# A change to a kernel

A Trainium2 kernel in raw Bass. Each change is traced through the code before it is run; then its result is given, and at the end why.

## The inputs

From the reference program:

~~~python
D_MODEL = 1024
BATCH = 1
SEQ = 256
DEPTH = 2
N_MEM = 256
EPS = 1e-6
MOBA_HEADS = 8
MOBA_HEAD_DIM = 64
MOBA_BLOCK = 256
MOBA_TOPK = 3
MOBA_Q_CHUNK = 64
A_WIDTH = MOBA_HEADS * MOBA_HEAD_DIM
POOL_WINDOWS = (2, 4, 8, 16)
POOL_GROUP = 128
POOL_WIDTH = POOL_GROUP * len(POOL_WINDOWS)
EV_IN = 3 * A_WIDTH + POOL_WIDTH
EV_MIX = A_WIDTH + POOL_WIDTH
SGU_GROUPS = 4
SGU_GROUP = 128
SGU_CHUNK = 128
SGU_WIDTH = SGU_GROUPS * SGU_GROUP
DN_HEADS = 4
DN_HEAD_DIM = 128
DN_WIDTH = DN_HEADS * DN_HEAD_DIM
DN_CONV = 4
DN_CHUNK = 64
OD_SPLITS = [2 * SGU_WIDTH, 2 * SGU_WIDTH + 3 * DN_WIDTH,
             2 * SGU_WIDTH + 4 * DN_WIDTH, 2 * SGU_WIDTH + 4 * DN_WIDTH + DN_HEADS]
OD_IN = 2 * SGU_WIDTH + 4 * DN_WIDTH + 2 * DN_HEADS
OD_MIX = SGU_WIDTH + DN_WIDTH
XATTN_HEADS = 4
XATTN_HEAD_DIM = D_MODEL // XATTN_HEADS
D_FF = 256 * ((8 * D_MODEL // 3 + 255) // 256)
FFN_CONV = 3
N_EVEN = (DEPTH + 1) // 2
N_ODD = DEPTH // 2
RET_HEADS = 4
RET_DK = 256
NSA_HD = 64
def setup_inputs(seed=0):
    out = dict(first_inputs(seed))
    for name, value in second_inputs(seed + 1).items():
        if name != "x":
            out[name + "_2"] = value
    return out
def setup_inputs(seed=0):
    import zlib
    import numpy as np
    out = dict(_drawn_inputs(seed))
    spreads = {}
    factors = {'mem_norm': 8.0,
     'norm_xattn': 8.0,
     'sgu_ln_g': 8.0,
     'sgu_ln_b': 8.0,
     'sgu_b': 6.03,
     'dn_norm_g': 6.533,
     'norm_mix_g_2': 5.153,
     'cmp_pos_k_2': 8.0,
     'cmp_pos_v_2': 8.0,
     'norm_ffn_g_2': 5.214,
     'norm_final_g_2': 5.466}
    for name, (base, spread) in spreads.items():
        noise = np.random.default_rng([zlib.crc32(name.encode()), seed]).standard_normal(out[name].shape)
        drawn = base * np.exp(spread * noise) if base else spread * noise
        out[name] = __import__('jax').numpy.asarray(drawn.astype(out[name].dtype))
    for name, factor in factors.items():
        out[name] = (out[name] * factor).astype(out[name].dtype)
    return out
~~~

## The kernel

This version passes the check below. Parts that the changes do not touch are left out, as marked.

~~~python
from contextlib import ExitStack
import math
import numpy as np
import concourse.bass as bass
from concourse import mybir
F32 = mybir.dt.float32
F32R = mybir.dt.float32r
ALU = mybir.AluOpType
ACT = mybir.ActivationFunctionType
AX = mybir.AxisListType
P = 128
SEQ = 256
TT = SEQ // P
# ... lines 14 to 27 left out
RET_HEADS, RET_DV = 4, 512
# ... lines 29 to 35 left out
assert N_CMP == CMP_SHIFT + CMP_SEEN
# ... lines 37 to 41 left out
HIDDEN_AT = 8384
# ... lines 43 to 54 left out
def constants():
# ... lines 56 to 63 left out
    dec = np.zeros((P, RET_HEADS, 384), np.float64)
    for h in range(RET_HEADS):
        lg = math.log(1.0 - 2.0 ** (-5.0 - h))
        for lo, hi, k0, q0 in ((0, 256, 0, 0), (256, 384, 128, 128)):
            diff = (q0 + np.arange(hi - lo))[None, :] - (k0 + i)[:, None]
            dec[:, h, lo:hi] = np.where(diff >= 0, np.exp(np.maximum(diff, 0) * lg), 0.0) / 16.0
    c["decay"] = dec.reshape(P, -1)
    pool = np.zeros((P, 4, TT, SEQ), np.float64)
    for g, w in enumerate(POOL_WINDOWS):
# ... lines 73 to 119 left out
assert ROWS["norm_mix"][0] == 0 and N_ROWS <= 512
class Banks:
    def __init__(self, full, empty):
        self.full, self.empty = full, empty
        self.used = [0] * len(full)
        self.uses = {}
    def take(self, pe, key, b):
        n = self.used[b]
        assert key not in self.uses, key
        self.uses[key] = (b, n)
# ... lines 130 to 132 left out
    def wait_full(self, eng, key):
        b, n = self.uses[key]
        eng.wait_ge(self.full[b], n + 1)
    def wait_emptied(self, eng, key):
        b, n = self.uses[key]
        eng.wait_ge(self.empty[b], n + 1)
class Steps:
    def __init__(self, sem, names):
        self.sem, self.names, self.marked = sem, names, 0
    def mark(self, name):
        assert self.names[self.marked % len(self.names)] == name, (name, self.names[self.marked % len(self.names)])
        self.marked += 1
        return self.sem, 1
    def after(self, name, i=0):
        return self.sem, i * len(self.names) + self.names.index(name) + 1
def build(nc, I, consts, out):
    ctx = ExitStack()
    with ctx:
        def sb(name, shape, dtype=F32):
            return ctx.enter_context(nc.sbuf_tensor(name, shape, dtype))
        def sem(name):
            return ctx.enter_context(nc.semaphore(name))
        ring = sb("ring", [P, RING, UNIT])
        h = sb("h", [P, TT, D])
        xnT = sb("xnT", [P, KT, SEQ])
        x_pair = sb("x_pair", [P, KT, 2, SEQ], F32R)
        x_hi, x_lo = x_pair[:, :, 0, :], x_pair[:, :, 1, :]
# ... lines 160 to 165 stand in the diff
        vecs = sb("vecs", [P, N_ROWS_PAD])
        cmpbias = sb("cmpbias", [P, TT, N_CMP, NSA_HEADS])
        rel = sb("rel", [BUCKETS + 1, NSA_HEADS])
        sums = sb("sums", [P, 6, 2])
        nmax = sb("nmax", [P, 6, 2])
        coef = sb("coef", [P, 6, 2])
        rstd = sb("rstd", [P, 2])
# ... lines 173 to 184 left out
        wba = sb("wba", [P, KT * 8 + 32])
        sel = sb("sel", [P, 96])
        dn_row = sb("dn_row", [P, 2, 4])
        dn_g = sb("dn_g", [P, P])
        sb("line_rest", [P, 8])
# ... lines 190 to 195 stand in the diff
            v = region[:, off:off + n]
            if len(shape) == 2:
                v = v.rearrange("p (a b) -> p a b", a=shape[0])
            if len(shape) == 3:
                v = v.rearrange("p (a b c) -> p a b c", a=shape[0], b=shape[1])
# ... lines 201 to 223 left out
        mem_parts = hidden[:, 1, 0:2 * KT, :]
# ... lines 225 to 228 left out
        f_hi, f_lo = hidden[:, 0, :, :], hidden[:, 1, :, :]
        o = HIDDEN_AT + 2 * FF_TILES * SEQ
# ... lines 231 to 234 left out
        assert o <= REGION, o
# ... lines 236 to 249 left out
        assert o <= REGION, o
# ... lines 251 to 256 left out
        CHUNKS = [np.s_[j * DN_CHUNK:(j + 1) * DN_CHUNK] for j in range(2)]
        d_zu, d_zv, d_lng, d_lnb = E[:, 0:2, :], E[:, 2:4, :], E[:, 4, :], E[:, 5, :]
        d_ws, d_wsT = (PT[:, j * 512:(j + 1) * 512].rearrange("p (a b) -> p a b", a=4) for j in range(2))
        bias, o = at(0, NSA_HEADS, 384)
        c_decay, o = at(o, RET_HEADS, 384)
        c_cos, o = at(o, SEQ)
        c_sin, o = at(o, SEQ)
        c_cmp, o = at(o, TT, N_CMP)
        c_fold, o = at(o, 32)
        assert o <= HIDDEN_AT
        a2 = HIDDEN_AT
# ... lines 268 to 275 stand in the diff
        n_ks, o = at(o, NSA_GROUPS, SEQ)
        n_kw, o = at(o, NSA_GROUPS, SEQ)
        n_vs, o = at(o, TT, NSA_GROUPS, NSA_HD)
        n_vw, o = at(o, TT, NSA_GROUPS, NSA_HD)
        n_kc, o = at(o, NSA_GROUPS, 32)
# ... lines 281 to 287 left out
        assert o <= REGION, o
        parts = hidden[:, :, :, :].rearrange("p a b c -> p (a b c)")[:, 0:32 * SEQ].rearrange("p (k n) -> p k n", n=SEQ)
        rt_lo, rt_hi = parts[:, 0:16, :], parts[:, 16:32, :]
        n_x = [E[:, 2 + j, :].rearrange("p (l c) -> p l c", l=16) for j in range(2)]
        n_hid = [E[:, j, 0:256] for j in range(2)]
        n_csT = E[:, 4, :]
        g_hi, g_lo = f_hi, f_lo
        assert a2 <= HIDDEN_AT
        o = HIDDEN_AT + 2 * FF_TILES * SEQ
# ... lines 297 to 305 left out
        onehot = [E[:, 0, :], E[:, 1, :]]
# ... lines 307 to 311 left out
        bank = [ctx.enter_context(nc.psum_tensor(f"bank{b}", [P, 512], F32)) for b in range(8)]
        full = [sem(f"bank_full{b}") for b in range(8)]
        empty = [sem(f"bank_empty{b}") for b in range(8)]
        landed = [[sem(f"half{j}_landed{s}") for j in range(2)] for s in range(RING)]
        w_hi_ready = sem("w_hi_ready")
        w_lo_ready = sem("w_lo_ready")
        piece_started = sem("piece_started")
# ... lines 319 to 324 stand in the diff
        first_rows = sem("first_rows")
        nothing_ready = sem("nothing_ready")
        first_quarter = sem("first_quarter")
        final_square = sem("final_square")
        out_done = sem("out_done")
# ... lines 330 to 366 left out
        gn_out = sem("gn_out")
# ... lines 368 to 389 left out
        def ffn_units(lst, tag, w_up, w_down):
            for j in range(FF_UNITS):
                unit(lst, f"{tag}up{j}", [
                    (lambda s, n=n: column_half(s, n), w_up[:, c:c + 256].rearrange("(k p) n -> p k n", p=P))
                    for n, c in enumerate((j * 256, D_FF + j * 256))])
            for j in range(DOWN_UNITS):
                rows(lst, f"{tag}down{j}", w_down, j * 512, min(4, FF_TILES - 4 * j))
        for L in range(2):
            if L == 0:
                for j, n in enumerate("qkvp"):
# ... lines 400 to 414 left out
        assert len(units) % RING == 0
        for i in range(2):
# ... lines 417 to 421 left out
            for j in range(4):
                cols(units, f"{L}vr{j}", w, V_R + j * 512, 512)
            for j in range(4):
                cols(units, f"{L}gr{j}", w, G_R + j * 512, 512)
# ... lines 426 to 457 left out
        index = {name: n for n, name in enumerate(order)}
        landed_at, transfers = {}, [[0, 0] for _ in range(RING)]
        for n, (name, halves) in enumerate(units):
            for j, loads in enumerate(halves):
# ... lines 462 to 466 left out
        BY_TOKENS = {"ev", "ep", "ozu", "ozv", "odg"} | {f"{L}{n}{j}" for L in (0, 1) for n in ("mix", "xo") for j in range(2)} \
            | {f"{L}xkv{j}" for L in (0, 1) for j in (2, 3)} | {f"{L}{n}{j}" for L in (2, 3) for n in ("vr", "gr") for j in range(4)} \
# ... lines 469 to 483 left out
        for name in order:
            if name in SPLIT:
                assert n_pieces % HELD == 0
# ... lines 487 to 544 left out
        B = Banks(full, empty)
        sgu_pool = Steps(sgu, ["rstd"])
# ... lines 547 to 597 left out
        def _(pe):
# ... lines 599 to 670 left out
            def split_token_major(name, x_hi, x_lo, key=None, second_half=None, after=None, made=None):
# ... lines 672 to 675 left out
                for k in range(KT):
# ... lines 677 to 686 left out
                    for t in range(TT):
                        hi, lo = x_hi[:, k, t * P:(t + 1) * P], x_lo[:, k, t * P:(t + 1) * P]
# ... lines 689 to 698 left out
            def last_by_tokens(tag, name, u, x_hi, x_lo, b0):
                n_last = pieces(name)
                assert n_last == HELD
                for t in range(TT):
                    for p in range(n_last):
# ... lines 704 to 706 left out
                        hi, lo = x_hi[:, kt, t * P:(t + 1) * P], x_lo[:, kt, t * P:(t + 1) * P]
# ... lines 708 to 718 left out
            def rows_projection(tag, n_units, x_hi, x_lo, tiles, ready, before_last=None):
                b0 = 2 * (index[f"{tag}0"] % 2)
                for u in range(n_units):
# ... lines 722 to 726 left out
                    for p in range(pieces(name)):
# ... lines 728 to 736 left out
                        for t in range(TT):
                            b = (b0 + 2 * n) % 4 + t
                            hi, lo = x_hi[:, kt, t * P:(t + 1) * P], x_lo[:, kt, t * P:(t + 1) * P]
# ... lines 740 to 998 left out
            def turn_sums():
# ... lines 1000 to 1006 left out
                for j, c in enumerate((c_cum, c_total, c_chunk0, c_chunk1)):
# ... lines 1008 to 1056 left out
            def block_products(out, t, left, right=None):
                for a in range(4):
                    for r in CHUNKS:
                        moving = ident[r, r] if right is None else right[r, 4 * t + a, :]
                        m = mm(out[r, a * DN_CHUNK:(a + 1) * DN_CHUNK], left[r, 4 * t + a, :], moving, start=True, stop=True)
# ... lines 1062 to 1118 left out
            for name, b, left in (("kv", 7, d_kd), ("o2", 6, d_QK)):
                B.take(pe, (name, 0), b)
                for a in range(4):
                    m = mm(bank[b][:, a * P:(a + 1) * P], left[0:DN_CHUNK, a, :], d_u[0:DN_CHUNK, a, :], start=True, stop=True)
# ... lines 1123 to 1160 left out
            for i in range(2):
# ... lines 1162 to 1164 left out
                channel_major(f"{L}qr1", x_parts)
                for j in range(2):
                    channel_major(f"{L}kr{j}", x_parts)
                spread_rstd(key)
                for j in range(4):
# ... lines 1170 to 1176 stand in the diff
                            m = mm(bank[b][:, lo:hi], r_kT[:, 2 * a + j, k0:k0 + P], r_qT[:, 2 * a + j, q0:SEQ],
                                   start=j == 0, stop=j == 1)
                    m.then_inc(full[b], 1)
                def turn_retention(a):
                    for t in range(TT):
                        pe.wait_ge(gn_out, i * 8 + (2 * a + t + 1))
# ... lines 1183 to 1187 left out
                for a in range(RET_HEADS):
                    token_major(f"{L}gr{a}", x_parts)
                    B.wait_emptied(pe, ("rs", L, a))
                    for t in range(TT):
                        B.wait_emptied(pe, (f"{L}vr{a}", "t", t))
# ... lines 1193 to 1200 stand in the diff
                token_major(f"{L}ma0", x_parts)
                turn_retention(RET_HEADS - 1)
                token_major(f"{L}ma1", x_parts)
                def ready(u):
                    for t in range(TT):
# ... lines 1206 to 1263 left out
                def early_heads():
# ... lines 1265 to 1272 left out
                    for t in range(TT):
                        b = B.uses[(f"{L}vv", "t", t)][0]
# ... lines 1275 to 1295 left out
        def _(sp):
# ... lines 1297 to 1307 left out
            def load_table():
                for j, name in enumerate(("bucket", "bucket_rev")):
# ... lines 1310 to 1312 left out
            def load_constants():
# ... lines 1314 to 1325 left out
                assert CONST_LOADS == 16
            for n, (name, halves) in enumerate(units):
# ... lines 1328 to 1331 left out
                for j, loads in enumerate(halves):
# ... lines 1333 to 1348 left out
        def _(pool):
# ... lines 1350 to 1355 left out
            def reciprocal_rms(key):
                pool.wait_ge(ms_ready, RMS.index(key) + 1)
                if key in ("out0", "out1"):
                    t = int(key[-1])
                    tt(rstd[:, t:t + 1], ms[:, t:t + 1], half[:, 0:1], ALU.pow).then_inc(rstd_ready, 1)
                elif key == "mem":
                    tt(rstd2[:, :], ms2[:, :], half[:, 0:2], ALU.pow).then_inc(rstd_ready, 1)
                elif key == "2m":
                    tt(rstd2[:, :], ms2[:, :], half[:, 0:2], ALU.pow)
                    pool.drain()
                    tt(rstd[:, :], rstd[:, :], rstd2[:, :], ALU.mult).then_inc(rstd_ready, 1)
                else:
                    tt(rstd[:, :], ms[:, :], half[:, 0:2], ALU.pow).then_inc(rstd_ready, 1)
            def remainders(*names, first=0, end=None):
                for name in names:
                    for p in range(first, end or pieces(name)):
                        pool.wait_ge(w_hi_ready, first_piece[name] + (p + 1))
                        src, view = piece_of(name, index[name] % RING, p)
                        tt(view(w_lo), src, view(w_hi), ALU.subtract).then_inc(w_lo_ready, 1)
# ... lines 1375 to 1405 left out
            tt(mv[:, 0:2, 1], mv[:, 0:2, 1], half[:, 0:2], ALU.pow).then_inc(*sgu_pool.mark("rstd"))
# ... lines 1407 to 1436 left out
            for i in range(2):
# ... lines 1438 to 1448 left out
                for a, following in enumerate((f"{L}gr1", f"{L}gr2", f"{L}gr3", f"{L}ma0")):
                    remainders(following, end=HELD - 1)
                    pool.wait_ge(gn_var, i * RET_HEADS + a + 1)
# ... lines 1452 to 1464 left out
        def _(act):
            A = nc.scalar.activation
            def copy(o, i_, **kw):
                return A(o, i_, ACT.Copy, **kw)
            def round_weights(name, first=0, end=None, read=None):
# ... lines 1470 to 1473 left out
                for p in range(first, end or pieces(name)):
# ... lines 1475 to 1485 left out
                    copy(view(w_hi), src).then_inc(w_hi_ready, 1)
# ... lines 1487 to 1492 left out
            def high_x(key, ks):
                z, g = NORMS.index(key), gains(key)
                for k in ks:
                    half_key, src = turned_bank(key, k)
                    B.wait_full(act, half_key)
                    copy(x_hi[:, k, :], src, scale=g(k)).then_inc(x_hi_ready, 1)
            def high_mix(L, ks):
                for k in ks:
                    B.wait_full(act, ("mixT2", L, k))
                    copy(x_hi[:, k, :], bank[4 + k % 4][:, 0:SEQ]).then_inc(mixed_hi_ready, 1)
# ... lines 1503 to 1526 left out
            def probabilities(pair):
                for par in range(2):
                    B.wait_full(act, (pair.key, "T", par))
                    copy(turned[:, pair.pt0 + par, :], bank[6 * par][:, 0:384]).then_inc(empty[6 * par], 1)
# ... lines 1531 to 1546 left out
            def probabilities_cross(hd):
                B.wait_full(act, (hd.key, "T"))
                b = B.uses[(hd.key, "T")][0]
                copy(turned_cross[:, hd.at % 2, :], bank[b][:, :]).then_inc(empty[b], 1)
            def evacuate(key, dst, **kw):
                b = B.uses[key][0]
                B.wait_full(act, key)
                n = int(np.prod(dst.shape[1:]))
                src = bank[b][:, 0:n]
                if len(dst.shape) == 3:
                    src = src.rearrange("p (a b) -> p a b", a=dst.shape[1])
                f = kw.pop("func", ACT.Copy)
                A(dst, src, f, **kw).then_inc(empty[b], 1)
# ... lines 1560 to 1588 left out
            copy(xs_table, bank[4][0:NSA_HEADS, 0:3 * P]).then_inc(empty[4], 1)
# ... lines 1590 to 1598 left out
            def cross(L):
                round_weights(f"{L}xkv0")
                for j in range(2):
                    round_weights(f"{L}xkv{j + 1}")
                    high_x(f"{L}x", range(4 * j, 4 * j + 4))
                    for q in range(2):
                        evacuate((f"{L}xkv{j}", q), x_kT[:, 4 * j + 2 * q:4 * j + 2 * q + 2, :])
                for j in range(2):
                    round_weights(f"{L}xkv3" if j == 0 else f"{L}xq0")
                    for t in range(TT):
                        evacuate((f"{L}xkv{j + 2}", "t", t), x_v[:, t, j * 512:(j + 1) * 512])
# ... lines 1610 to 1613 left out
            def ffn_conv(L):
                first_unit(f"{L}up0", f"{L}f")
                r0 = ROWS["ffn_conv"][0] + L * 3 * 2 * FF_TILES + 2 * 2 * FF_TILES
                def last_tap(j, q):
                    n = L * FF_UNITS + j
                    key = (f"{L}up{j}", q)
                    b = B.uses[key][0]
# ... lines 1621 to 1623 left out
                    for c in range(2):
                        row = r0 + q * FF_TILES + 2 * j + c
                        m = copy(f_y[j % 2][:, 2 * q + c, :], bank[b][:, c * SEQ:(c + 1) * SEQ], scale=vecs[:, row:row + 1])
                    m.then_inc(ff_in, 1)
                def silu(j):
                    act.wait_ge(ff_conv, L * FF_UNITS + j + 1)
                    A(bank[4 + j % 2][:, :], f_y[j % 2][:, 0:2, :].rearrange("p a b -> p (a b)"), ACT.Silu).then_inc(ff_act, 1)
# ... lines 1631 to 1670 left out
            def last_tap(j):
                act.wait_ge(*DV.after(f"scaled{j}"))
                for c in range(4 * j, 4 * j + 4):
                    b = B.uses[(("odq", "odk", "odv")[j], c % 4 // 2)][0]
                    m = copy(d_cv[:, c, :], bank[b][:, c % 2 * SEQ:(c % 2 + 1) * SEQ], scale=vecs[:, r_conv + c:r_conv + c + 1])
                m.then_inc(*DA.mark(f"tap{j}"))
            def silu(j):
                act.wait_ge(*DV.after(f"conv{j}"))
                v = d_cv[:, 4 * j:4 * j + 4, :]
                A(v, v, ACT.Silu).then_inc(*DA.mark(f"silu{j}"))
            def gelu(n, dst):
                for t in range(TT):
                    evacuate((f"o{n}", "t", t), dst[:, t, :], func=ACT.Gelu_apprx_tanh, scale=rstd[:, t:t + 1])
# ... lines 1684 to 1688 left out
            evacuate("baT", d_baT)
            last_tap(1)
            B.wait_full(act, "ba")
            for t in range(TT):
                m = A(small[:, 5, 4 * t:4 * t + 4], bank[4][:, 8 * t:8 * t + 4], ACT.Sigmoid, scale=rstd[:, t:t + 1])
# ... lines 1694 to 1700 left out
            A(small[:, 2, :], small[:, 1, :], ACT.Exp, scale=-1.0)
# ... lines 1702 to 1706 left out
            evacuate("ssT", d_ssT)
# ... lines 1708 to 1710 left out
            copy(small[:, 6:8, :].rearrange("p a b -> p (a b)"), bank[5][:, 0:16])
# ... lines 1712 to 1727 left out
            for c in range(8):
                m = A(d_A[:, c, :], d_A[:, c, :], ACT.Exp, bias=small[:, 14, c:c + 1], scale=-1.0)
# ... lines 1730 to 1737 left out
            for t in range(TT):
                evacuate(("odg", "t", t), d_gate[:, t, :], func=ACT.Silu, scale=rstd[:, t:t + 1])
            def high_dmix(ks):
                for k in ks:
                    B.wait_full(act, ("dmixT", k))
                    b = B.uses[("dmixT", k)][0]
                    copy(x_hi[:, k, :], bank[b][:, 0:SEQ]).then_inc(mixed_hi_ready, 1)
            for v in range(1, 6):
                for t in range(TT):
                    B.wait_full(act, ("X", v, t))
                    copy(b_X[:, 4 * t:4 * t + 4, :], blocks_of(bank[4 + t])).then_inc(empty[4 + t], 1)
                if v in (3, 4):
                    high_dmix((2 * (v - 3), 2 * (v - 3) + 1))
            for t in range(TT):
                evacuate(("u", t), d_u[:, 4 * t:4 * t + 4, :])
                for j, r in enumerate(CHUNKS):
                    b = B.uses["wT", t, j][0]
                    B.wait_full(act, ("wT", t, j))
                    copy(d_wT[:, 4 * t:4 * t + 4, r], blocks_of(bank[b])).then_inc(empty[b], 1)
# ... lines 1757 to 1765 left out
            for q in range(2):
                copy(mem_hi[:, 4 * q:4 * q + 4, :], memT[:, 4 * q:4 * q + 4, :]).then_inc(mem_rounded, 1)
# ... lines 1768 to 1771 left out
            for i in range(2):
                L = 2 + i
                first_unit(f"{L}qr0", f"{L}m")
                for name in ("qr1", "kr0", "kr1", "vr0"):
                    round_weights(f"{L}{name}")
                act.wait_ge(rstd_ready, RMS.index(f"{L}m") + 1)
# ... lines 1778 to 1784 stand in the diff
                        copy(rt_hi[:, 4 * a:4 * a + 4, t * P:(t + 1) * P],
                             bank[4 + t][:, :].rearrange("p (a b) -> p a b", a=4)).then_inc(rt_hi_ready, 1)
# ... lines 1787 to 1793 stand in the diff
                def gate_a(j):
                    for t in range(TT):
                        evacuate((f"{L}ma{j}", "t", t), E[:, 2 * j + t, :], func=ACT.Sigmoid, scale=rstd[:, t:t + 1])
                round_weights(f"{L}ma1", 0, HELD - 1)
                gate_a(0)
                retention_high(RET_HEADS - 1)
# ... lines 1800 to 1806 left out
                for t in range(TT):
                    for n in range(2):
                        evacuate((f"{L}oret", t, n), y_ret[:, t, n * 512:(n + 1) * 512])
                for j, n in enumerate("kv"):
# ... lines 1811 to 1815 left out
                def hidden_copy(j):
                    B.wait_full(act, ("hid", L, j))
                    copy(n_hid[j], bank[6][:, 0:256]).then_inc(empty[6], 1)
# ... lines 1819 to 1824 left out
                evacuate(("hidT", L), n_hT[:, :, :, :].rearrange("p a b c -> p (a b c)"), func=ACT.Gelu_apprx_tanh)
# ... lines 1826 to 1828 left out
                for par in range(2):
                    for g in range(2):
                        m = copy(n_kc[HALVES[par], g, 16 * par:16 * par + N_CMP], bank[4][0:NSA_HD, g * N_CMP:(g + 1) * N_CMP])
                m.then_inc(empty[4], 1)
                B.wait_full(act, ("vc", L))
                for r in range(4):
                    m = copy(n_vc[32 * r:32 * r + N_CMP, r // 2, :, r % 2 * 64:r % 2 * 64 + 64], bank[5][0:N_CMP, 0:P].rearrange("p (a b) -> p a b", a=2))
                m.then_inc(empty[5], 1)
                round_weights(f"{L}vv", 0, HELD - 1)
                def gate_b(j):
                    for t in range(TT):
                        evacuate((f"{L}mb{j}", "t", t), xs[:, t, j * 512:(j + 1) * 512], func=ACT.Sigmoid, scale=rstd[:, t:t + 1])
# ... lines 1841 to 1847 left out
                for t in range(TT):
                    b = B.uses[(f"{L}vv", "t", t)][0]
                    B.wait_full(act, (f"{L}vv", "t", t))
                    for c0, dst in ((0, n_vs), (P, n_vw)):
                        copy(dst[:, t, :, :], bank[b][:, c0:c0 + P].rearrange("p (a b) -> p a b", a=2), scale=rstd[:, t:t + 1])
                    A(n_gate[:, t, :], bank[b][:, 2 * P:VALUES], ACT.Sigmoid, scale=rstd[:, t:t + 1]).then_inc(empty[b], 1)
                round_weights(f"{L}mb1", HELD)
                exps(nsa_heads(i)[0])
                for t in range(TT):
                    evacuate(("pcT", L, t), n_pcT[:, :, t * P:(t + 1) * P])
                exps(nsa_heads(i)[1])
                for t in range(TT):
                    evacuate((f"{L}mb1", "t", t), xs[:, t, 512:D], func=ACT.Copy, scale=rstd[:, t:t + 1])
# ... lines 1861 to 1869 left out
                for j in range(FF_UNITS):
# ... lines 1871 to 1877 left out
                    if f"{L}up{j}" in WIDE:
                        for c in range(2):
                            b = B.uses[(f"{L}up{j}", c)][0]
                            A(g_s[j % 2][:, c, :], bank[b][:, 0:SEQ], ACT.Silu).then_inc(empty[b], 1)
                    else:
                        evacuate((f"{L}up{j}", 0), g_s[j % 2][:, 0:2, :], func=ACT.Silu)
# ... lines 1884 to 1888 left out
            for t in range(TT):
                B.wait_emptied(act, ("3down", t, 1))
                A(E[:, t, :], h[:, t, 512:D], ACT.Square, scale=D ** -0.5, accum_out=ms2[:, t:t + 1]).then_inc(final_square, 1)
                act.wait_ge(gained, t + 1)
                act.wait_ge(rstd_ready, RMS.index(f"out{t}") + 1)
                copy(xs[:, t, 0:512], xs[:, t, 0:512], scale=rstd[:, t:t + 1]).then_inc(out_done, 1)
# ... lines 1895 to 1897 left out
        def _(dve):
            tt, ts, stt = nc.vector.tensor_tensor, nc.vector.tensor_scalar, nc.vector.scalar_tensor_tensor
# ... lines 1900 to 1904 left out
            def mean_square(src, dst):
# ... lines 1906 to 1914 left out
                stt(dst, h_mv[:, :, 1], EPS, dst, ALU.add, ALU.add).then_inc(ms_ready, 1)
            def add_half(key, n):
                for t, k in enumerate(before_norm(key)[n]):
                    b = B.uses[k][0]
# ... lines 1919 to 1921 left out
            def low_x(key, ks):
                z, g = NORMS.index(key), gains(key)
                for k in ks:
                    half_key, src = turned_bank(key, k)
                    dve.wait_ge(x_hi_ready, KT * z + k + 1)
                    stt(x_lo[:, k, :], src, g(k), x_hi[:, k, :], ALU.mult, ALU.subtract).then_inc(empty[4 + k % 4], 1)
# ... lines 1928 to 1938 left out
            def whole_x():
                for q in range(4):
                    v = np.s_[:, 2 * q:2 * q + 2, :]
                    m = tt(xnT[v], x_hi[v], x_lo[v], ALU.add)
                m.then_inc(xn_ready, 1)
            def evacuate_split(key, where):
                B.wait_full(dve, key)
                b = B.uses[key][0]
                hi, lo = x_hi[where], x_lo[where]
                src = bank[b][:, :].rearrange("p (a b) -> p a b", a=hi.shape[1])
                nc.vector.tensor_copy(hi, src)
                drain()
                tt(lo, src, hi, ALU.subtract).then_inc(empty[b], 1)
            def split_memory():
                for q in range(2):
                    dve.wait_ge(mem_rounded, q + 1)
                    m = tt(mem_lo[:, 4 * q:4 * q + 4, :], memT[:, 4 * q:4 * q + 4, :], mem_hi[:, 4 * q:4 * q + 4, :], ALU.subtract)
                m.then_inc(mem_split, 1)
            def evacuate_turned(*name, i=0):
                for t in range(TT):
                    for q in range(2):
                        B.wait_full(dve, (*name, t, q))
                        dve.wait_ge(mixed_hi_ready, 4 * i + 2 * t + q + 1)
                        v = np.s_[:, 4 * q:4 * q + 4, t * P:(t + 1) * P]
                        tt(x_lo[v], bank[4 + 2 * t + q][:, :].rearrange("p (a b) -> p a b", a=4), x_hi[v],
                           ALU.subtract).then_inc(empty[4 + 2 * t + q], 1)
            def finish():
# ... lines 1966 to 1989 left out
                def store_half(t):
                    dve.wait_ge(rstd_ready, RMS.index(f"out{t}") + 1)
                    stt(xs[halves_[2 + t]], h[halves_[2 + t]], rstd[:, t:t + 1], gain_row[:, 512:D], ALU.mult, ALU.mult).then_inc(h_done, 1)
# ... lines 1993 to 2019 left out
            def scale(pair):
# ... lines 2021 to 2052 left out
            def evacuate(key, dst):
                b = B.uses[key][0]
                B.wait_full(dve, key)
                src = bank[b][:, 0:int(np.prod(dst.shape[1:]))]
                if len(dst.shape) == 3:
                    src = src.rearrange("p (a b) -> p a b", a=dst.shape[1])
                nc.vector.tensor_copy(dst, src).then_inc(empty[b], 1)
# ... lines 2060 to 2066 left out
            def evacuate_scaled(key, dst, scale=1.0):
                b = B.uses[key][0]
                B.wait_full(dve, key)
                stt(dst, bank[b][:, :].rearrange("p (a b) -> p a b", a=2), scale, two(R_b[:, :]), ALU.mult, ALU.mult).then_inc(empty[b], 1)
# ... lines 2071 to 2097 left out
            tt(rel_r[:, NSA_HEADS:2 * NSA_HEADS], rel[:, :], rel_r[:, 0:NSA_HEADS], ALU.subtract).then_inc(table_split, 1)
# ... lines 2099 to 2110 left out
            for t in range(TT):
                B.wait_full(dve, ("ev", "t", t))
                b = B.uses[("ev", "t", t)][0]
                ts(e_v[:, t, :], bank[b][:, :], rstd[:, t:t + 1], None, ALU.mult).then_inc(empty[b], 1)
# ... lines 2115 to 2130 left out
            for t in range(TT):
                B.wait_full(dve, ("ep", "t", t))
                b = B.uses[("ep", "t", t)][0]
                ts(e_p[:, t, :], bank[b][:, :], rstd[:, t:t + 1], None, ALU.mult).then_inc(empty[b], 1)
# ... lines 2135 to 2144 left out
            for q in range(2):
# ... lines 2146 to 2154 left out
                tt(x_lo[v], mixT[v], x_hi[v], ALU.subtract).then_inc(empty[b], 1)
# ... lines 2156 to 2191 left out
            def split_hidden(v, hi, lo, j):
# ... lines 2193 to 2195 left out
                tt(lo[:, 2 * j:2 * j + 2, :], v, hi[:, 2 * j:2 * j + 2, :], ALU.subtract).then_inc(ff_h, 1)
# ... lines 2197 to 2272 left out
            stt(pair(4), pair(4), -1.0, small[:, 19:20, 0:4].broadcast_to([P, 2, 4]), ALU.mult, ALU.mult).then_inc(*DV.mark("g"))
# ... lines 2274 to 2284 left out
            stt(S(13), S(6), math.log(P ** -0.5), S(10), ALU.add, ALU.add)
            tt(S(14), S(6), S(11), ALU.add)
            tt(S(17), S(7), S(6), ALU.subtract)
# ... lines 2288 to 2313 left out
            shift(d_QK, "rowb", c_dmask_t, ALU.subtract, "shift_b")
# ... lines 2315 to 2321 left out
            dve.wait_ge(*sgu_pool.after("rstd"))
            for t in range(TT):
                ts(d_zv[:, t, :], d_zv[:, t, :], mv[:, t, 0:1], mv[:, t, 1:2], ALU.subtract, ALU.mult)
# ... lines 2325 to 2330 left out
            for t in range(TT):
                B.wait_full(dve, ("kk", t))
                for a in range(4):
                    c = 4 * t + a
                    for j, r in enumerate(CHUNKS):
                        k0 = a * P + j * DN_CHUNK
                        m = stt(b_A[r, c, :], bank[4 + t][r, k0:k0 + DN_CHUNK], small[r, 5, c:c + 1], d_A[r, c, r], ALU.mult, ALU.mult)
# ... lines 2338 to 2345 left out
            for t in range(TT):
                w = np.s_[:, 4 * t:4 * t + 4, :]
                B.wait_full(dve, ("X", 0, t))
                tt(b_U[w], eye, blocks_of(bank[4 + t]), ALU.subtract).then_inc(empty[4 + t], 1)
                tt(b_T[w], eye, b_B[0][w], ALU.subtract).then_inc(*DV.mark(f"T0{t}"))
            dve.wait_ge(*DA.after("decay_b"))
            for t in range(TT):
                B.wait_full(dve, ("kq", t))
                b = B.uses[("kq", t)][0]
# ... lines 2355 to 2358 left out
            def low_dmix(ks):
                for k in ks:
                    b = B.uses[("dmixT", k)][0]
                    dve.wait_ge(mixed_hi_ready, k + 1)
                    tt(x_lo[:, k, :], bank[b][:, 0:SEQ], x_hi[:, k, :], ALU.subtract).then_inc(empty[b], 1)
# ... lines 2364 to 2366 left out
            for t in range(TT):
                B.wait_full(dve, ("sgu", t))
                for g in range(SGU_G):
                    m = stt(xs[:, t, g * P:(g + 1) * P], bank[6 + t][:, g * P:(g + 1) * P], vecs[:, b0 + g:b0 + g + 1],
# ... lines 2371 to 2373 left out
            for v in range(1, 6):
                for t in range(TT):
                    for n, dst, b in (("YT", b_U, t), ("Y", b_T, 6 + t))[0:1 if v == 5 else 2]:
                        B.wait_full(dve, (n, v, t))
                        w = dst[:, 4 * t:4 * t + 4, :]
                        tt(w, w, blocks_of(bank[b]), ALU.subtract).then_inc(empty[b], 1)
# ... lines 2380 to 2384 left out
            def d_out(t):
                dve.wait_ge(*DP.after(f"orstd{t}"))
                for a in range(4):
                    o = xs[:, t, 512 + a * P:512 + (a + 1) * P]
                    m = stt(o, o, small[:, 22, 4 * t + a:4 * t + a + 1], d_gate[:, t, a * P:(a + 1) * P], ALU.mult, ALU.mult)
# ... lines 2390 to 2394 left out
            for c in range(1, 4):
                t, e = c // 2, c % 2
                lo, hi = 64 * e, 64 * e + 64
                B.wait_emptied(dve, ("u", t))
                B.wait_full(dve, ("ws", c))
                tt(d_vn[lo:hi, e, :], d_u[lo:hi, 4 * t:4 * t + 4, :].rearrange("p a b -> p (a b)"), bank[4][lo:hi, :],
                   ALU.subtract).then_inc(empty[4], 1)
                if c < 3:
                    B.wait_full(dve, ("kv", c))
                    for a in range(4):
                        m = stt(d_state[:, a, :], d_state[:, a, :], small[:, 8 + e, 4 * t + a:4 * t + a + 1], bank[7][:, a * P:(a + 1) * P],
# ... lines 2406 to 2408 left out
                o = xs[lo:hi, t, 512:1024]
                tt(o.rearrange("p (a b) -> p a b", a=4), bank[5][lo:hi, :].rearrange("p (a b) -> p a b", a=4),
                   spread(small[lo:hi, 18, 4 * t:4 * t + 4], P), ALU.mult).then_inc(empty[5], 1)
                drain()
                B.wait_full(dve, ("o2", c))
                tt(o, bank[6][lo:hi, :], o, ALU.add).then_inc(empty[6], 1)
# ... lines 2415 to 2423 left out
            def leave_block1():
                dve.wait_ge(rstd_ready, RMS.index("leave") + 1)
                dve.wait_ge(gain_loads, 16)
                for t in range(TT):
                    for n in range(2):
                        v = h[:, t, n * 512:(n + 1) * 512]
                        stt(v, v, rstd[:, t:t + 1], gain_row[:, n * 512:(n + 1) * 512], ALU.mult, ALU.mult)
                drain()
                mean_square(h, ms2[:, :])
            for i in range(2):
# ... lines 2434 to 2436 left out
                for r in range(8):
                    key = (f"{L}{'qk'[r // 4]}r{(r % 4) // 2}", r % 2)
                    b = B.uses[key][0]
                    B.wait_full(dve, key)
                    src = bank[b][:, :].rearrange("p (a b) -> p a b", a=2)
                    for n, table in enumerate((c_cos, c_sin)):
                        dst = E[:, 2 * (r % 2) + n, :].rearrange("p (a b) -> p a b", a=2)
# ... lines 2444 to 2447 left out
                    xc = E[:, 2 * (r % 2), :].rearrange("p (a b) -> p a b", a=2)
                    xsn = E[:, 2 * (r % 2) + 1, :].rearrange("p (a b) -> p a b", a=2)
                    tt(dst[:, 0, :], xc[:, 0, :], xsn[:, 1, :], ALU.subtract)
                    tt(dst[:, 1, :], xc[:, 1, :], xsn[:, 0, :], ALU.add).then_inc(rotated, 1)
                    if r == 1 and i == 0:
                        leave_block1()
                drain()
                spread_rstd(f"{L}m")
                for lo, hi, q0 in ((0, SEQ, 0), (SEQ, 384, P)):
                    r_ = R_b[:, q0:SEQ].rearrange("p (o n) -> p o n", o=1).broadcast_to([P, RET_HEADS, SEQ - q0])
# ... lines 2458 to 2468 stand in the diff
                        dve.wait_ge(rt_hi_ready, i * 2 * RET_HEADS + (2 * a + t + 1))
                        where = np.s_[:, 4 * a:4 * a + 4, t * P:(t + 1) * P]
                        tt(rt_lo[where], bank[4 + t][:, :].rearrange("p (a b) -> p a b", a=4), rt_hi[where],
                           ALU.subtract).then_inc(empty[4 + t], 1)
                for a in range(RET_HEADS):
                    tiles = [(t, 2 * a + t, 6 + t, xs[:, t, (a % 2) * 512:(a % 2 + 1) * 512]) for t in range(TT)]
                    for t, r, b, o in tiles:
                        B.wait_full(dve, ("ro", L, a, t))
# ... lines 2477 to 2482 left out
                    dve.wait_ge(gn_rstd, i * RET_HEADS + a + 1)
                    for t, r, b, o in tiles:
                        if a >= 2:
                            B.wait_emptied(dve, ("rT", L, a - 2, t))
                        ts(o, bank[b][:, :], mv[:, r, 0:1], mv[:, r, 1:2], ALU.subtract, ALU.mult).then_inc(empty[b], 1)
# ... lines 2488 to 2494 stand in the diff
                B.wait_full(dve, (f"{L}oret", 1, 1))
                nc.vector.memset(n_kc.rearrange("p a b -> p (a b)"), 0.0)
                for v in (n_vc, n_pc):
                    m = nc.vector.memset(v.rearrange("p a b c -> p (a b c)"), 0.0)
                m.then_inc(zero_ready, 1)
                for n in range(2):
                    for t in range(TT):
# ... lines 2502 to 2504 left out
                        tt(v, v, E[:, 2 * n + t, :], ALU.mult)
                drain()
                B.wait_full(dve, (f"{L}kk", 0))
                b = B.uses[(f"{L}kk", 0)][0]
# ... lines 2509 to 2518 left out
                for j, n in enumerate(("cmp_pos_k_2", "cmp_pos_v_2")):
# ... lines 2520 to 2524 left out
                b = B.uses[(f"{L}kk", 1)][0]
                B.wait_full(dve, (f"{L}kk", 1))
                for j, dst in enumerate((n_ks, n_kw)):
# ... lines 2528 to 2550 left out
                tt(flat, flat, spread(n_s[:, 0, :], N_CMP), ALU.subtract).then_inc(*ND.mark("cz"))
# ... lines 2552 to 2568 left out
                def low_mix(n):
                    for k in range(4 * n, 4 * n + 4):
                        dve.wait_ge(mixed_hi_ready, 8 + 8 * i + k + 1)
                        tt(x_lo[:, k, :], bank[4 + k % 4][:, 0:SEQ], x_hi[:, k, :], ALU.subtract).then_inc(empty[4 + k % 4], 1)
                for n in range(2):
                    if n:
                        dve.wait_ge(*NA.after("gate", i))
                    for t in range(TT):
                        B.wait_emptied(dve, (f"{L}mb{n}", "t", t))
                        B.wait_full(dve, (f"{L}onsa{n}", "t", t))
                        b = B.uses[(f"{L}onsa{n}", "t", t)][0]
                        tt(bank[b][:, :], bank[b][:, :], xs[:, t, n * 512:(n + 1) * 512], ALU.mult)
                    drain()
                    for t in range(TT):
                        b = B.uses[(f"{L}onsa{n}", "t", t)][0]
# ... lines 2584 to 2588 left out
                for j in range(FF_UNITS):
                    if f"{L}up{j}" in WIDE:
# ... lines 2591 to 2595 left out
                        products = [bank[B.uses[(f"{L}up{j}", 2 + c)][0]] for c in range(2)]
# ... lines 2597 to 2602 left out
                        for c in range(2):
                            tt(g_lo[:, 2 * j + c, :], products[c][:, 0:SEQ], g_hi[:, 2 * j + c, :],
                               ALU.subtract).then_inc(empty[B.uses[(f"{L}up{j}", 2 + c)][0]], 1)
# ... lines 2606 to 2611 left out
                    b = B.uses[(f"{L}up{j}", 1)][0]
# ... lines 2613 to 2619 left out
                    tt(g_lo[:, 2 * j:2 * j + 2, :], v, g_hi[:, 2 * j:2 * j + 2, :], ALU.subtract).then_inc(empty[b], 1)
# ... lines 2621 to 2650 left out
~~~

## The check

Each version is built for the chip and then run in the instruction-level simulator with its race detector on. The run must end, and the outputs must be finite and agree with the reference within bounds. A version can fail by a data race, a semaphore race, a deadlock, NaN or inf, wrong values, a read of memory that it has not written, or a refusal by the build. The simulator fills memory that was never written with NaN and refuses most reads of bytes that still belong to an earlier tile.

## Change 1, to the kernel above

~~~diff
--- before.py
+++ after.py
@@ -160,6 +160,8 @@
         w_hi = sb("w_hi", [P, HELD, PIECE], F32R)
         w_lo = sb("w_lo", [P, HELD, PIECE], F32R)
         xs = sb("xs", [P, TT, D])
+        with ExitStack() as below:
+            rs_parts = below.enter_context(nc.sbuf_tensor("retention_scores", [P, 8, 384], F32R))
         E = sb("E", [P, 6, 512])
         PT = sb("PT", [P, 4 * 384])
         ident = sb("ident", [P, P])
@@ -190,6 +192,9 @@
         with ExitStack() as below:
             below.enter_context(nc.sbuf_tensor("below_hidden", [P, HIDDEN_AT], F32))
             hidden = below.enter_context(nc.sbuf_tensor("hidden", [P, 2, FF_TILES, SEQ], F32R))
+        with ExitStack() as below:
+            below.enter_context(nc.sbuf_tensor("below_low_values", [P, HIDDEN_AT + 8192], F32))
+            low_values = below.enter_context(nc.sbuf_tensor("low_values", [P, RET_HEADS, TT, RET_DV], F32R))
         region = sb("region", [P, REGION])
         def at(off, *shape):
             n = int(np.prod(shape))
@@ -268,8 +273,12 @@
         r_qT, o = at(a2, KT, SEQ)
         r_kT, o = at(o, KT, SEQ)
         r_v, o = at(o, RET_HEADS, TT, RET_DV)
+        assert RET_HEADS * 384 * 2 == 6 * 512
         r_g, o = at(o, TT, 2048)
         R_decay, o = at(o, RET_HEADS, 384)
+        r_v_hi = hidden[:, :, :, :].rearrange("p a b c -> p (a b c)")[:, 4096:8192].rearrange("p (a t n) -> p a t n", a=RET_HEADS, t=TT)
+        r_v_lo = low_values[:, :, :, :]
+        rs_hi, rs_lo = rs_parts[:, 0:RET_HEADS, :], rs_parts[:, RET_HEADS:2 * RET_HEADS, :]
         assert o <= REGION, o
         n_qT, o = at(a2 + 2048, KT, SEQ)
         y_ret, _ = at(a2, TT, D)
@@ -319,6 +328,9 @@
         rt_hi_ready = sem("rt_hi_ready")
         mixed_hi_ready = sem("mixed_hi_ready")
         mem_split = sem("mem_split")
+        values_rounded = sem("retention_values_rounded")
+        scores_scaled = sem("retention_scores_scaled")
+        scores_rounded = sem("retention_scores_rounded")
         mem_rounded = sem("mem_rounded")
         x_hi_ready = sem("x_hi_ready")
         ident_loaded = sem("ident_loaded")
@@ -1170,7 +1182,7 @@
                     token_major(f"{L}vr{j}", x_parts)
                 pe.wait_ge(rotated, i * 8 + 8)
                 for a in range(RET_HEADS):
-                    b = 4 + a % 2
+                    b = 4 + a
                     B.take(pe, ("rs", L, a), b)
                     for lo, hi, k0, q0 in ((0, 256, 0, 0), (256, 384, P, P)):
                         for j in range(2):
@@ -1193,8 +1205,9 @@
                     for t in range(TT):
                         B.take(pe, ("ro", L, a, t), 6 + t)
                         for j in range(t + 1):
-                            m = mm(bank[6 + t][:, :], E[:, a, (j * SEQ if j else t * P):(j * SEQ if j else t * P) + P],
-                                   r_v[:, a, j, :], start=j == 0, stop=j == t)
+                            q = np.s_[:, a, (j * SEQ if j else t * P):(j * SEQ if j else t * P) + P]
+                            for n, (left, right) in enumerate(((rs_hi, r_v_hi), (rs_hi, r_v_lo), (rs_lo, r_v_hi))):
+                                m = mm(bank[6 + t][:, :], left[q], right[:, a, j, :], start=j == 0 and n == 0, stop=j == t and n == 2)
                         m.then_inc(full[6 + t], 1)
                     if a:
                         turn_retention(a - 1)
@@ -1778,7 +1791,12 @@
                 for a in range(RET_HEADS):
                     round_weights(f"{L}vr{a + 1}" if a < 3 else f"{L}gr0")
                     for t in range(TT):
-                        evacuate((f"{L}vr{a}", "t", t), r_v[:, a, t, :], scale=rstd[:, t:t + 1])
+                        key = (f"{L}vr{a}", "t", t)
+                        B.wait_full(act, key)
+                        copy(r_v_hi[:, a, t, :], bank[B.uses[key][0]][:, :], scale=rstd[:, t:t + 1]).then_inc(values_rounded, 1)
+                for a in range(RET_HEADS):
+                    act.wait_ge(scores_scaled, i * RET_HEADS + a + 1)
+                    copy(rs_hi[:, a, :], bank[4 + a][:, 0:384]).then_inc(scores_rounded, 1)
                 def retention_high(a):
                     for t in range(TT):
                         B.wait_full(act, ("rT", L, a, t))
@@ -1787,7 +1805,9 @@
                 for a, following in enumerate((f"{L}gr1", f"{L}gr2", f"{L}gr3", f"{L}ma0")):
                     round_weights(following, 0, HELD - 1)
                     for t in range(TT):
-                        evacuate((f"{L}gr{a}", "t", t), r_g[:, t, a * RET_DV:(a + 1) * RET_DV], func=ACT.Silu, scale=rstd[:, t:t + 1])
+                        B.wait_full(act, ("ro", L, a, t))
+                    for t in range(TT):
+                        evacuate((f"{L}gr{a}", "t", t), r_v[:, a, t, :], func=ACT.Silu, scale=rstd[:, t:t + 1])
                     if a:
                         retention_high(a - 1)
                     round_weights(following, HELD - 1)
@@ -2458,11 +2478,20 @@
                     tt(R_decay[:, :, lo:hi], c_decay[:, :, lo:hi], r_, ALU.mult)
                 drain()
                 for a in range(RET_HEADS):
+                    for t in range(TT):
+                        b = B.uses[(f"{L}vr{a}", "t", t)][0]
+                        dve.wait_ge(values_rounded, i * 2 * RET_HEADS + (2 * a + t + 1))
+                        stt(r_v_lo[:, a, t, :], bank[b][:, :], rstd[:, t:t + 1], r_v_hi[:, a, t, :], ALU.mult, ALU.subtract).then_inc(empty[b], 1)
+                for a in range(RET_HEADS):
                     b = B.uses[("rs", L, a)][0]
                     B.wait_full(dve, ("rs", L, a))
                     for t, lo, hi in ((0, 0, SEQ), (1, SEQ, 384)):
-                        m = stt(E[:, a, lo:hi], bank[b][:, lo:hi], rstd[:, t:t + 1], R_decay[:, a, lo:hi], ALU.mult, ALU.mult)
-                    m.then_inc(empty[b], 1)
+                        m = stt(bank[b][:, lo:hi], bank[b][:, lo:hi], rstd[:, t:t + 1], R_decay[:, a, lo:hi], ALU.mult, ALU.mult)
+                    m.then_inc(scores_scaled, 1)
+                for a in range(RET_HEADS):
+                    b = B.uses[("rs", L, a)][0]
+                    dve.wait_ge(scores_rounded, i * RET_HEADS + a + 1)
+                    tt(rs_lo[:, a, :], bank[b][:, 0:384], rs_hi[:, a, :], ALU.subtract).then_inc(empty[b], 1)
                 def retention_low(a):
                     for t in range(TT):
                         B.wait_full(dve, ("rT", L, a, t))
@@ -2488,7 +2517,7 @@
                     drain()
                     for t, r, b, o in tiles:
                         B.wait_emptied(dve, (f"{L}gr{a}", "t", t))
-                        tt(o, o, r_g[:, t, a * RET_DV:(a + 1) * RET_DV], ALU.mult).then_inc(gn_out, 1)
+                        tt(o, o, r_v[:, a, t, :], ALU.mult).then_inc(gn_out, 1)
                     if a:
                         retention_low(a - 1)
                 retention_low(RET_HEADS - 1)
~~~

### Trace

1. Hunks in order.
 - `rs_parts`, F32R [P, 8, 384], is allocated and released just before `E`.
 - `low_values`, F32R [P, 4, 2, 512], is allocated above a filler of `HIDDEN_AT + 8192` words and released before `region`.
 - Views `r_v_hi`, `r_v_lo`, `rs_hi`, `rs_lo` and an assert are added.
 - Semaphores `values_rounded`, `scores_scaled`, `scores_rounded` are added.
 - PE scores move from banks 4, 5 to banks 4..7. The `ro` products become three F32R products per j.
 - ACT copies values to `r_v_hi`, rounds scores, waits on `ro`, and puts the gates into `r_v`.
 - DVE makes `r_v_lo`, scales scores in place, makes `rs_lo`, and multiplies by `r_v`.

2. Addresses. `rs_parts` holds 8*384 = 3072 words and `E` holds 6*512 = 3072, so they coincide and `PT` is untouched. Relative to a2: `r_qT` 0..2048, `r_kT` 2048..4096, `r_v` 4096..8192, `r_g` 8192..12288, `R_decay` from 12288. `r_v_hi` is hidden[4096:8192], which is exactly `r_v`. `low_values` begins at HIDDEN_AT+8192, which is exactly `r_g`. No printed line in the retention part still uses `r_g`. `hidden` has 2*22*256 = 11264 words, so the slice is inside. The fillers are 33536 and 66304 bytes, both multiples of 64. No growth in space follows.

3. Does `rt_lo` destroy something live? `rt_lo` is parts[16:32], words 4096..8192, the same bytes as `r_v`. `rt_lo[:, 4a:4a+4]` starts at 4096+1024a and is 1024 long. `r_v[:, a]` is the same block. For a=0, ACT writes gate 0, DVE reads it in `tt(o, o, r_v[:, a, t, :], ALU.mult)` for both t, and only at a=1 does `retention_low(0)` write the block. That write waits for `("rT", L, 0, t)`, which PE issues after `gn_out`. Gate 1 lies in block 1 and is untouched. For a=3, `retention_low(RET_HEADS - 1)` follows the loop. The live ranges are disjoint.

4. Does the gate overwrite values still read by PE? ACT waits `B.wait_full(act, ("ro", L, a, t))` for t = 0 and 1 before either write. Bank 6 fills after the t=0 products and bank 7 after t=1, whose last product reads `r_v_hi[:, a, 1]`. DVE's earlier read of `r_v_hi` for the low part increments `empty[b]`, and PE waits for that through `B.wait_emptied(pe, (f"{L}vr{a}", "t", t))`. Both readers are ordered before ACT.

5. `rt_hi` covers words 0..4096, the q and k tiles. Retention transposes follow all four score products on PE, and `retention_high` waits for the transposes. The tensor page has matmuls completing in program order, so this remains safe.

6. Values through the banks. ACT copies the bank, increments `values_rounded`; DVE waits 2a+t+1 (1, 2, ... 8 for i=0; 9..16 for i=1), reads the bank and increments `empty`. Two engines read one bank, but the wait puts DVE after ACT, so the collision warned of on the Trainium skill's PSUM page does not arise. Each use still gives exactly one empty increment. DVE reads `rstd` after ACT, which had waited for `rstd_ready`.

7. Can PE stall in vr2? Its banks need vr0 emptied, hence DVE past the eight rotations and `spread_rstd`. On PE the q and k projections and `spread_rstd(key)` all precede vr0, so DVE gets there. ACT rounds vr1 and then copies vr0; rounding vr1 needs vr0's pieces consumed and vr1's first five started, not vr0's banks emptied. The last trip, gr0 before the copy of vr3, needs vr3's products, whose banks were emptied from vr1. PE moves on.

8. Scores. Heads 0..3 take banks 4, 5, 6, 7 once each, so none waits for another. DVE: `stt(bank[b][:, lo:hi], ...)` over 0..256 and 256..384, one PSUM input, F32 output; the increment rides on the second, after the first on a strict FIFO engine. ACT waits i*4+a+1, copies 384 words, and increments; DVE waits the same count and subtracts. DVE rereads its own scaled words only after a round trip through ACT, so its earlier write is complete. Columns 384..511 are never read.

9. E against `rs_parts`. Rotation products sit in `E[:, 0:4]`, read by DVE before the scaling; ACT writes `rs_hi` (words 0..1536) after `scores_scaled`. `rs_lo` is words 1536..3072, so it newly covers the rest of E row 3 and rows 4 and 5. Named printed users there are `n_csT`, `d_lng`, `d_lnb`, and `d_zv` and `n_x` in rows 2 and 3, all in other phases. The omitted lines could name another. `gate_a(0)` writes words 0..1024 after ma0 fills, and PE issues ma0 after the a=3 `ro` products. `gate_a(1)` writes 1024..2048, which cuts into `rs_lo` heads 0 and 1, but ma1 is later still. The order holds.

10. `ro` products. Columns: t=0 j=0 gives 0..128; t=1 j=0 gives 128..256; j=1 gives 256..384. These match the decay layout. Start is only at j=0, n=0; stop at j=t, n=2. Both operands are F32R, each written through an F32R tensor by ACT or DVE. hi*hi, hi*lo and lo*hi are summed; the dropped lo*lo term is tiny. Before them PE waits `("rs", L, a)` emptied, which covers `rs_hi` as well as `rs_lo`, and both value tiles emptied.

11. First take of bank 6 by `ro` head 0. It now waits on head 2's scores, bank 7 on head 3's. DVE produces all four low parts with no dependence on `ro`, and ACT's four roundings precede its gate loop. No cycle.

12. Gate loop with the new ACT wait. At a=0 ACT rounds gr1's early pieces (needs gr0 consumed), then waits for ro 0. PE needs nothing further from ACT between gr0 and ro 0. At a=2 PE needs gr2's last piece, rounded by ACT at the end of a=1 after `retention_high(0)`. That needs rT 0, issued by PE at a=1 after ro 1. Banks 6 and 7 for ro 2 need DVE's `ts` at a=1, preceding its wait on the gate. Pool's last remainder for gr2 needs `gn_var` of head 1, which needs only ro 1. At a=3 DVE's `ts` waits for rT 1 emptied, by its own `retention_low(1)` at a=2, needing `retention_high(1)` on ACT at a=2. Every edge points backwards.

13. `r_v_lo` is written earlier than `r_g` was. Earlier occupants are hidden words and FFN scratch, whose consumers finish before the norm that feeds these projections. `R_decay` begins above it. The later NSA tiles follow the projections PE issues after ro 3.

14. Weighing. Layout, counts, banks and the wait graph close on printed lines. The riskiest new access is the gate written over `r_v_hi`, closed by `B.wait_full(act, ("ro", L, a, t))`. Next is `rs_lo` over rows 4 and 5 of E, where some users lie in omitted lines. The forecast is that this version should pass.

Verdict before the run: it passes the check (chance of passing: 84 in 100).

### Result

The version failed with a data race.

~~~text
RaceCondition: Single-core race (core 0)
WRITE(hidden) without proper synchronization with prior op READ(region) which is DVE instruction #870, but this WRITE is only synchronized with DVE instructions through #869.
Prior Instruction I-24343 : DVE TensorTensor wait:S[bank_empty1]>=42 out=[dt.float32@xs_set+1024:[[2048, 128], [1, 512]]] in=[dt.float32@xs_set+1024:[[2048, 128], [1, 512]], dt.float32@region_set+12992:[[23300, 128], [1, 512]]] op=AluOpType.mult  update:S[gn_out]++1
Current Instruction I-20668 : ACT Activation wait:S[bank_full4]>=41 out=[dt.float32r@hidden_set+4096:[[11264, 128], [256, 4], [1, 128]]] in=[dt.float32@bank4_set:[[512, 128], [1, 512]], 0, 1, 0] func=ActivationFunctionType.Copy  update:S[rt_hi_ready]++1
~~~

## Trying a fix

The prior operation is DVE's gate product for head 0, t=1. It reads region word 12992 = 8384 + 4096 + 512, `r_v[:, 0, 1, :]`. The current one is ACT's copy for head 0, t=0. Because `rt_lo, rt_hi = parts[:, 0:16, :], parts[:, 16:32, :]`, it starts at hidden word 4096, and its four blocks at step 256 reach 4992, over that gate's 4608..5120. ACT follows transpose t=0, which PE issues after `gn_out` counts only head 0's first product. The change's `tt(o, o, r_v[:, a, t, :], ALU.mult)` sets this off; `r_g` was clear of `rt_hi`. A repair can order both products before the first copy. PE's wait in `turn_retention` does so for every head with one existing wait.

~~~diff
--- before.py
+++ after.py
@@ -1192,5 +1192,5 @@
                 def turn_retention(a):
                     for t in range(TT):
-                        pe.wait_ge(gn_out, i * 8 + (2 * a + t + 1))
+                        pe.wait_ge(gn_out, i * 8 + (2 * a + TT))
                         B.take(pe, ("rT", L, a, t), 4 + t)
                         for k in range(4):
~~~

Both gate reads of a head now precede its transposes on PE, and ACT copies only after `bank_full` of those transposes. The count 2a + 2 is reached without them: DVE's products need the head's gates, which ACT evacuates before that head's copies, and transposes of head a - 2 only. No space or increment changes. The remaining risk is a second race behind this one, such as left-out users of E rows 4 and 5. Chance of passing: 86 in 100.

The patched version passed the check.

The pass confirms that the race is gone and that the raised wait brings no deadlock. It does not test the count for each head alone, and the patched version was not run on a chip. The patch cures the fault and keeps all of the change. It gives up the overlap of a head's t=0 transposes with its t=1 gate product. The same count waited for by ACT in `retention_high` would order the copies and let PE issue those transposes after the first product.

## Why change 1 failed

A write must be ordered after every earlier reader of its bytes. The message reports that ACT's copy is ordered after DVE's instruction #869 but not after the reader, #870. On a chip the same order is missing: the Trainium skill's overview calls unsynchronised access by independent engines a real hazard. How often it would corrupt the gate there was not measured. Before the change PE alone read `r_v`, in products that it issued before the head's transposes, so the per-tile wait was enough.

The trace in hindsight. Step 3 went wrong: "`rt_lo` is parts[16:32], words 4096..8192, the same bytes as `r_v`". The printed assignment gives that half to `rt_hi`. The swap made the writer DVE, the same engine as the gate's reader, so the hazard seemed closed by DVE's own order. Step 5 repeats it with "`rt_hi` covers words 0..4096"; what it says of the q and k tiles belongs to `rt_lo`, so it did not examine ACT's copy over the gates. Step 3's conclusion, "The live ranges are disjoint", is therefore false for `rt_hi`.

Step 3 also took `("rT", L, 0, t)` as following `gn_out` as a whole, though PE waited separately for each t. It compared whole 1024-word blocks and never set one tile's strided slice against the other tile's contiguous gate. With the views read correctly, one trip for head 0 and t=0 would have shown the overlap. The patched version makes step 3's reading of that wait true.

Step 14 named the opposite overwrite, the gate over `r_v_hi`, as riskiest. Its claim that layout and wait graph "close on printed lines" was false, since the printed assignment of `rt_lo, rt_hi` and the printed wait in `turn_retention` leave this order open.

To carry over. When a buffer is moved under an existing view, read which name owns which half from the assignment, then compare each per-tile write, with its strides, with every reader's bytes. Check that the order covers the last reader of those bytes, which need not be the one with the same index.
